# A change to a kernel

A Trainium2 kernel in Tile. Each change is traced through the code before it is run; then its result is given, and at the end why.

## The inputs

From the reference program:

~~~python
D_MODEL = 1024
BATCH = 1
SEQ = 128
DEPTH = 2
DEC_BATCH = 1
DEC_SEQ = 256
PAST_LEN = 128
GRID_W = 64
MIX_WIDTH = D_MODEL
A_WIDTH = MIX_WIDTH // 2
A_HEADS = 4
A_V_DIM = A_WIDTH // A_HEADS
A_QK_DIM = A_V_DIM // 2
B_WIDTH = MIX_WIDTH // 4
C_WIDTH = MIX_WIDTH - A_WIDTH - B_WIDTH
C_GROUPS = 4
C_GROUP_DIM = C_WIDTH // C_GROUPS
CHUNK = 128
CONV_W = 3
D_FF = 4 * D_MODEL
Q_BLOCK = 128
ROPE_BASE = 10000.0
ROPE_AXIS_DIM = A_QK_DIM // 2
IN_WIDTH = 3 * A_WIDTH + 3 * B_WIDTH + 2 * C_WIDTH
EPS = 1e-6
kernel_name = 'hybrid_diffattn_conv_chunkmlp_prefix_dit'
_drawn_inputs = setup_inputs
def setup_inputs(seed: int = 0) -> dict:
    key = jax.random.key(seed)
    ks = jax.random.split(key, 24)
    n = lambda k, s, sc: jax.random.normal(k, s, jnp.float32) * sc
    return {
        'x_prompt': n(ks[0], (BATCH, SEQ, D_MODEL), 1.0),
        'x_sample': n(ks[1], (DEC_BATCH, DEC_SEQ, D_MODEL), 1.0),
        'cache_k': n(ks[2], (DEC_BATCH, DEPTH, PAST_LEN, A_HEADS, 2 * A_QK_DIM), 1.0),
        'cache_v': n(ks[3], (DEC_BATCH, DEPTH, PAST_LEN, A_HEADS, A_V_DIM), 1.0),
        'c': n(ks[4], (DEC_BATCH, D_MODEL), 1.0),
        'c_ctx': n(ks[5], (D_MODEL,), 1.0),
        'w_mod': n(ks[6], (DEPTH, D_MODEL, 6 * D_MODEL), 0.5 * D_MODEL ** -0.5),
        'b_mod': n(ks[7], (DEPTH, 6 * D_MODEL), 0.02),
        'norm_mix': 1.0 + n(ks[8], (DEPTH, D_MODEL), 0.02),
        'norm_mlp': 1.0 + n(ks[9], (DEPTH, D_MODEL), 0.02),
        'w_in': n(ks[10], (DEPTH, D_MODEL, IN_WIDTH), D_MODEL ** -0.5),
        'lam_q1': n(ks[11], (DEPTH, A_QK_DIM), 0.1),
        'lam_k1': n(ks[12], (DEPTH, A_QK_DIM), 0.1),
        'lam_q2': n(ks[13], (DEPTH, A_QK_DIM), 0.1),
        'lam_k2': n(ks[14], (DEPTH, A_QK_DIM), 0.1),
        'subln': 1.0 + n(ks[15], (DEPTH, A_V_DIM), 0.02),
        'conv_w': n(ks[16], (DEPTH, CONV_W, B_WIDTH), CONV_W ** -0.5),
        'conv_b': n(ks[17], (DEPTH, B_WIDTH), 0.02),
        'w_s': n(ks[18], (DEPTH, C_GROUPS, CHUNK, CHUNK), CHUNK ** -0.5),
        'b_s': 1.0 + n(ks[19], (DEPTH, C_GROUPS, CHUNK), 0.02),
        'w_out': n(ks[20], (DEPTH, MIX_WIDTH, D_MODEL), MIX_WIDTH ** -0.5),
        'w_up': n(ks[21], (DEPTH, D_MODEL, D_FF), D_MODEL ** -0.5),
        'w_down': n(ks[22], (DEPTH, D_FF, D_MODEL), D_FF ** -0.5),
        'norm_final': 1.0 + n(ks[23], (D_MODEL,), 0.02),
    }
def setup_inputs(seed=0):
    import zlib
    import numpy as np
    out = dict(_drawn_inputs(seed))
    spreads = {}
    factors = {'norm_mix': 2.843,
     'norm_mlp': 4.576,
     'lam_q1': 6.32,
     'lam_k1': 6.1,
     'lam_q2': 7.442,
     'lam_k2': 8.0,
     'subln': 64.0,
     'conv_b': 24.869,
     'b_s': 25.344,
     'norm_final': 8.447,
     'cache_k': 8.0,
     'cache_v': 8.0}
    for name, (base, spread) in spreads.items():
        noise = np.random.default_rng([zlib.crc32(name.encode()), seed]).standard_normal(out[name].shape)
        drawn = base * np.exp(spread * noise) if base else spread * noise
        out[name] = __import__('jax').numpy.asarray(drawn.astype(out[name].dtype))
    for name, factor in factors.items():
        out[name] = (out[name] * factor).astype(out[name].dtype)
    return out
~~~

## The kernel

This version passes the check below.

~~~python
import heapq
import math
from contextlib import ExitStack
import concourse.bass as bass
import concourse.tile as tile
from concourse import mybir
from concourse._compat import with_exitstack
F32 = mybir.dt.float32
F32R = mybir.dt.float32r
AF = mybir.ActivationFunctionType
ALU = mybir.AluOpType
AX = mybir.AxisListType
P = 128
DM = 1024
KT = DM // P
DEPTH = 2
TP = 128
TS = 256
T = TP + TS
NH = 4
GRID_W = 64
EPS = 1e-6
FT = 4 * DM // P
HALF = FT // 2
NPRE = (3, 2)
PARTS = 4
WAIT = {
    "sums_up": (8, 7),
    "sums_down": (5, 0),
    "hid0": (1, 1),
    "hid1": (3, 3),
    "later": (4, 4),
    "later2": (4, 6),
    "spread": (2, 0),
    "final": (4, 3, 3, 3),
    "rstd": (3, 9),
    "at0": (1, 1),
    "at1": (2, 1),
    "at2": (3, 3),
    "at3": (2, 2),
    "at4": (5, 5),
    "at5": (1, 3),
    "at6": (4, 2),
    "at7": (2, 2),
    "at8": (2, 2),
    "at9": (2, 2),
    "at10": (3, 4),
    "at11": (1, 1),
    "at12": (1, 1),
    "k0": (1, 1),
    "k1": (5, 5),
    "k2": (1, 3),
    "q0": (1, 1),
    "q1": (5, 6),
    "q2": (1, 2),
    "fh0": (14, 14),
    "fh1": (2, 5),
    "fh2": (2, 2),
    "fh3": (5, 5),
    "cv0": (1, 3),
    "cv1": (2, 2),
    "cv2": (2, 3),
    "cm0": (1, 1),
    "sy": (2, 2),
    "normed": (3, 3),
    "wait_normed": (1, 12),
    "mix": (4, 4),
    "heads": (4, 1),
    "mods": (5, 0),
    "mods0": (2, 0),
    "sums": (7, 0),
    "sums0": (58, 0),
    "unit0": (24, 24),
    "head": (24, 24),
    "late": (0, 5),
    "unit": (8, 8),
}
GROUPS = ((0, 0, TP), (1, TP, T))
S_BMOD, S_NMIX, S_NMLP, S_SUBLN, S_CW, S_CB = 0, 48, 56, 64, 65, 71
S_LAYER = 73
S_FINAL = DEPTH * S_LAYER
S_ALL = S_FINAL + KT
Q0, K0, V0, GB0, GC0, XI0, U0, VS0 = 0, 512, 1024, 1536, 1792, 2048, 2304, 2560
TE = T + 2
@with_exitstack
def dit_kernel(ctx, tc, xT, cT, wmod, wmodT, wall, ck, cv, ws, lam, bs_in, small, rope, ident_in, yT, kT_out, v_out):
    nc = tc.nc
    const = ctx.enter_context(tc.tile_pool(name="const", bufs=1))
    wpool = ctx.enter_context(tc.tile_pool(name="wpool", bufs=1))
    work = ctx.enter_context(tc.tile_pool(name="work", bufs=2))
    ps = ctx.enter_context(tc.tile_pool(name="ps", bufs=1, space=bass.MemoryType.PSUM))
    ET = mybir.EngineType
    ctx.enter_context(tc.manual_schedule(engines={ET.PE, ET.Activation, ET.DVE, ET.Pool}))
    mm = nc.tensor.matmul
    ahead = wpool.tile([P, 1024], F32, tag="raw", name="raw", bufs=6)
    nc.sync.dma_start(ahead, wmod[0, 0])
    c_sb = const.tile([P, KT, 2], F32, name="c_sb")
    nc.sync.dma_start(c_sb, cT)
    ident = const.tile([P, P], F32, name="ident")
    x = const.tile([P, KT, T], F32, name="x")
    sm = const.tile([P, S_ALL], F32, name="sm")
    bs = const.tile([P, DEPTH, 2, P], F32, name="bs")
    rp = const.tile([P, 2, TS], F32, name="rp")
    ones_d = const.tile([P, P], F32, name="ones_d")
    nc.vector.memset(ones_d, 1.0 / DM)
    sel = const.tile([P, 2], F32, name="sel")
    sh = const.tile([P, KT, 32], F32, name="sh")
    nc.vector.memset(sh, 0.0)
    nc.scalar.preload_act_table_set("natural_log_exp_and_others")
    sct = const.tile([P, KT, 32], F32, name="sct")
    nc.vector.memset(sct, 0.0)
    se = const.tile([P, KT, 2], F32, name="se")
    nc.scalar.activation(se, c_sb, AF.Exp, scale=-1.0)
    nc.vector.tensor_scalar_add(se, se, 1.0)
    nc.vector.reciprocal(se, se)
    nc.vector.tensor_mul(sct[:, :, 0:2], c_sb, se)
    queue = []
    clock = [0, 0]
    def start(gen, delay=0):
        clock[1] += 1
        heapq.heappush(queue, (clock[0] + delay, clock[1], gen))
    def step():
        _, _, gen = heapq.heappop(queue)
        wait = next(gen, None)
        if wait is not None:
            start(gen, wait)
    def go(gen):
        wait = next(gen, None)
        if wait is not None:
            start(gen, wait)
    def tick(n=1):
        for _ in range(n):
            clock[0] += 1
            while queue and queue[0][0] <= clock[0]:
                step()
    def drain():
        while queue:
            clock[0] = max(clock[0], queue[0][0])
            step()
    def once(f, *args):
        f(*args)
        yield from ()
    def steps(gen, n, every):
        for i in range(n):
            next(gen, None)
            if i < n - 1:
                yield every
    ready = []
    state = {"chunk": 0}
    def raw_chunk(src):
        r = wpool.tile([P, 1024], F32, tag="raw", name="raw", bufs=6)
        nc.sync.dma_start(r, src)
        return r
    def refill(r=None):
        i = state["chunk"]
        if i == wall.shape[0]:
            return
        state["chunk"] = i + 1
        if r is None:
            r = raw_chunk(wall[i])
        hi = wpool.tile([P, 1024], F32R, tag="whi", name="whi", bufs=4)
        lo = wpool.tile([P, 1024], F32R, tag="wlo", name="wlo", bufs=4)
        ready.append((hi, lo))
        nc.scalar.copy(hi, r)
        yield 2
        nc.vector.tensor_sub(lo, r, hi.bitcast(F32))
    def chunk():
        return ready.pop(0)
    def acc_tile(name="acc"):
        return ps.tile([P, 512], F32, tag="acc", name=name, bufs=4)
    def misc_tile(name="misc"):
        return ps.tile([P, 512], F32, tag="misc", name=name, bufs=3)
    def temp(name):
        return work.tile([P, T], F32, name=name, tag="tA", bufs=4)
    def mm3(out, w, a, wsl, asl, first, last):
        (wh, wl), (ah, al) = w, a
        mm(out, wh[wsl], ah[asl], start=first, stop=False)
        mm(out, wh[wsl], al[asl], start=False, stop=False)
        mm(out, wl[wsl], ah[asl], start=False, stop=last)
    modv = [const.tile([P, 6, KT, 2], F32, name=f"modv{d}") for d in range(DEPTH)]
    amix = [const.tile([P, KT, 2], F32, name=f"amix{d}") for d in range(DEPTH)]
    amlp = [const.tile([P, KT, 2], F32, name=f"amlp{d}") for d in range(DEPTH)]
    def mod_done(d, v, base, dts=slice(0, KT)):
        def column(o):
            c = sm[:, d * S_LAYER + o + dts.start : d * S_LAYER + o + dts.stop]
            return c.unsqueeze(2).to_broadcast([P, dts.stop - dts.start, 2])
        nc.vector.tensor_add(modv[d][:, v, dts], base[:, dts], column(S_BMOD + v * KT))
        if v in (1, 4):
            nc.vector.scalar_tensor_tensor(
                (amix if v == 1 else amlp)[d][:, dts],
                modv[d][:, v, dts],
                1.0,
                column(S_NMIX if v == 1 else S_NMLP),
                ALU.add,
                ALU.mult,
            )
    def mod_products():
        for i, (d, v) in enumerate(MOD_PE):
            pm = ps.tile([P, 256], F32, tag="mod", name="pm", bufs=1)
            tr = work.tile([P, KT, 32], F32, name="tr", tag="rtmp", bufs=1)
            n = per = PARTS if i == 0 else 1
            width = 256 // n
            for f in range(n):
                own = slice(f * width, f * width + width)
                for q in range(KT // per):
                    w = ahead if (i, f, q) == (0, 0, 0) else raw_chunk(wmod[i, f * KT // per + q])
                    for k in range(per):
                        kt = q * per + k
                        for j in range(4):
                            mm(
                                pm[32 * j : 32 * j + 32, own],
                                sct[:, kt, :],
                                w[:, (4 * k + j) * width : (4 * k + j + 1) * width],
                                start=(kt == 0),
                                stop=(kt == KT - 1),
                            )
                    yield
                dts = slice(f * KT // n, (f + 1) * KT // n)
                nc.vector.transpose(tr[:, dts].rearrange("p a b -> p (a b)"), pm[:, own])
                mod_done(d, v, tr[:, :, 0:2], dts)
                yield
    hh = const.tile([P, KT, TE], F32R, name="hh")
    hl = const.tile([P, KT, TE], F32R, name="hl")
    cb = const.tile([P, 2, DM], F32, name="cb")
    rows = const.tile([P, 256], F32R, name="rows")
    pick = const.tile([P, 4, 2], F32R, name="pick")
    def spread_silu():
        part = work.tile([P, 2, KT, 32], F32, name="part", tag="e")
        hr = work.tile([P, KT, 2], F32R, name="hr", bufs=1)
        nc.gpsimd.memset(part[:, 0], 0.0)
        nc.scalar.copy(hr, sct[:, :, 0:2])
        nc.vector.tensor_copy(part[:, 0, :, 0:2], hr.bitcast(F32))
        nc.vector.tensor_sub(part[:, 0, :, 2:4], sct[:, :, 0:2], hr.bitcast(F32))
        nc.vector.transpose(*(part[:, i].rearrange("p a b -> p (a b)") for i in (1, 0)))
        nc.scalar.copy(rows, part[:, 1].rearrange("p a b -> p (a b)"))
        ident4 = ident.rearrange("p (j g) -> p j g", j=4)
        nc.vector.tensor_add(pick, ident4[:, :, 0:2], ident4[:, :, 2:4])
        nc.vector.reduce_sum(sel, ident.rearrange("p (j g) -> p g j", j=4)[:, 0:2], axis=AX.X)
        yield
        for g in range(2):
            out = cb[:, g].rearrange("p (k j c) -> p j k c", k=KT, j=4)
            for j in (0, 2):
                pb = misc_tile("pb")
                for i in range(2):
                    mm(pb[:, 256 * i : 256 * i + 256], pick[:, j + i, g : g + 1].to_broadcast([P, P]), rows, start=True, stop=True)
                nc.scalar.copy(out[:, j : j + 2], pb.rearrange("p (j k c) -> p j k c", j=2, k=KT))
                yield
    def mod_sums():
        for i, (d, v) in enumerate(MOD_DVE):
            mr = work.tile([P, KT, 2], F32, name="mr", bufs=2)
            for dt in range(KT):
                w = raw_chunk(wmodT[i, dt])
                for g in range(2):
                    junk = work.tile([P, DM], mybir.dt.bfloat16, name="junk", bufs=1)
                    nc.vector.scalar_tensor_tensor(
                        junk, w, 1.0, cb[:, g], ALU.mult, ALU.mult, accum_out=mr[:, dt, g : g + 1]
                    )
                    if (dt, g) == (KT - 1, 1):
                        mod_done(d, v, mr)
                    yield
    products = mod_products()
    sums = mod_sums()
    stat = {}
    def stat_tile(dt, eng=nc.gpsimd):
        sq = temp("sq")
        nc.scalar.activation(sq, x[:, dt, :], AF.Square)
        if dt == 0:
            stat["sq0"] = sq
        elif dt == 1:
            stat["acc"] = work.tile([P, T], F32, name="sacc", bufs=1)
            nc.vector.scalar_tensor_tensor(stat["acc"], stat["sq0"], 8.0 * EPS, sq, ALU.add, ALU.add)
        else:
            eng.tensor_add(stat["acc"], stat["acc"], sq)
    def rsqrt_refined(y, a, ms):
        nc.vector.tensor_mul(a, y, y)
        nc.vector.scalar_tensor_tensor(a, a, -0.5, ms, ALU.mult, ALU.mult)
        nc.vector.scalar_tensor_tensor(y, a, 1.5, y, ALU.add, ALU.mult)
    def rstd_of_x():
        pm = misc_tile("pstat")
        mm(pm[:, 0:T], ones_d, stat["acc"], start=True, stop=True)
        y = stat["rstd"] = work.tile([P, T], F32, name="rstd", bufs=1)
        yield 2
        nc.scalar.activation(y, pm[:, 0:T], AF.Ln)
        nc.scalar.activation(y, y, AF.Exp, scale=-0.5)
        yield 2
        a = work.tile([P, T], F32, name="rtmp", tag="rtmp", bufs=1)
        rsqrt_refined(y, a, pm[:, 0:T])
    def normed(scale, shift, every):
        def times(dt):
            t = temp("t")
            for g, a, b in GROUPS:
                nc.vector.scalar_tensor_tensor(
                    t[:, a:b], x[:, dt, a:b], scale[:, dt, g : g + 1], stat["rstd"][:, a:b], ALU.mult, ALU.mult
                )
            return t
        t = times(0)
        for dt in range(KT):
            for g, a, b in GROUPS:
                nc.scalar.activation(hh[:, dt, a:b], t[:, a:b], AF.Identity, bias=shift[:, dt, g : g + 1])
            ahead = times(dt + 1) if dt + 1 < KT else None
            for g, a, b in GROUPS:
                nc.vector.scalar_tensor_tensor(
                    hl[:, dt, a:b], t[:, a:b], shift[:, dt, g : g + 1], hh[:, dt, a:b].bitcast(F32),
                    ALU.add, ALU.subtract,
                )
            t = ahead
            if dt + 1 < KT:
                yield every
    def scaled_high(dt, scale):
        for g, a, b in GROUPS:
            nc.scalar.activation(hh[:, dt, a:b], x[:, dt, a:b], AF.Identity, scale=scale[:, dt, g : g + 1])
    def scaled_low(dt, scale):
        for g, a, b in GROUPS:
            nc.vector.scalar_tensor_tensor(
                hl[:, dt, a:b], x[:, dt, a:b], scale[:, dt, g : g + 1], hh[:, dt, a:b].bitcast(F32),
                ALU.mult, ALU.subtract,
            )
    def shift_columns(shift):
        nc.scalar.copy(hh[:, :, T:TE], shift)
        nc.vector.tensor_sub(hl[:, :, T:TE], shift, hh[:, :, T:TE].bitcast(F32))
    def residual(dt, pacc, gate):
        for g, a, b in GROUPS:
            nc.vector.scalar_tensor_tensor(
                x[:, dt, a:b], pacc[:, a:b], gate[:, dt, g : g + 1], x[:, dt, a:b], ALU.mult, ALU.add
            )
    def final_scale(dt, cols=slice(0, T)):
        xs = x[:, dt, cols]
        nc.scalar.activation(xs, xs, AF.Identity, scale=sm[:, S_FINAL + dt : S_FINAL + dt + 1])
    def finish_x(dt, pacc, gate, scale, last=False):
        residual(dt, pacc, gate)
        if scale is not None:
            yield 1
            scaled_high(dt, scale)
            yield 1
            scaled_low(dt, scale)
            stat_tile(dt)
        elif last:
            yield 1
            stat_tile(dt)
            final_scale(dt)
    def proj_tiles(a, n=1, cols=T, name="acc", order=tuple(range(KT)), later=0, make=acc_tile):
        w = [chunk() for _ in range(n)]
        pt = [make(name) for _ in range(n)]
        for i0, kt in enumerate(order):
            for i in range(n):
                mm3(pt[i][:, 0:cols], w[i], a, (slice(None), slice(kt * P, kt * P + P)),
                    (slice(None), kt, slice(0, cols)), i0 == 0, i0 == KT - 1)
                tick()
        for _ in range(n):
            start(refill(), later) if later else go(refill())
        return pt if n > 1 else pt[0]
    def proj_tokens(a, width):
        n = 512 // width
        acc = [acc_tile("nat") for _ in range(-(-3 // n))]
        out = [acc[i // n][:, i % n * width : (i % n + 1) * width] for i in range(3)]
        per = 1024 // width
        for c in range(KT // per):
            wh, wl = chunk()
            for i in range(per):
                kt = c * per + i
                cols = slice(i * width, i * width + width)
                for tt in range(T // P):
                    ah = a[0][:, kt, tt * P : tt * P + P]
                    al = a[1][:, kt, tt * P : tt * P + P]
                    o = out[tt]
                    mm(o, ah, wh[:, cols], start=(kt == 0 and tt % n == 0), stop=False)
                    mm(o, ah, wl[:, cols], start=False, stop=False)
                    mm(o, al, wh[:, cols], start=False, stop=(kt == KT - 1 and (tt % n == n - 1 or tt == 2)))
                    if width == 512 or tt < 2:
                        tick(1 if tt < 2 else 2)
            go(refill())
        return out
    def shift_products(raws, bias, t0, t1):
        n = t1 - t0
        pb = misc_tile("psh")
        for r in range(2):
            for j in range(4):
                kt = 4 * r + j
                mm(pb[32 * j : 32 * j + 32, 0 : n * P], sh[:, kt, :], raws[:, t0:t1, kt * P : kt * P + P],
                   start=(r == 0), stop=(r == 1))
        yield 2
        sb = work.tile([P, 512], F32, name="shb", tag="e")
        nc.scalar.copy(sb[:, 0 : n * P], pb[:, 0 : n * P])
        yield 2
        po = misc_tile("psb")
        for i in range(n):
            mm(po[:, 2 * i : 2 * i + 2], sb[:, i * P : i * P + P], sel, start=True, stop=True)
        yield 2
        nc.vector.tensor_copy(bias[:, t0:t1], po[:, 0 : 2 * n].rearrange("p (i g) -> p i g", g=2))
    z = const.tile([P, T + 3], F32, name="z")
    nc.gpsimd.memset(z, 0.0)
    ZSEG = ((0, TP, 1), (TP, T, 2))
    KSEG = ((0, 0, TP, 0), (1, TP, T, 2 * TP))
    neg_lam = const.tile([P, DEPTH], F32, name="neg_lam")
    subg = const.tile([P, DEPTH], F32, name="subg")
    def lambdas(d):
        li = 0.8 - 0.6 * math.exp(-0.3 * d)
        lv = work.tile([P, 4, 64], F32, name="lv", tag="e")
        nc.sync.dma_start(lv, lam[d])
        yield 2
        pr = work.tile([P, 2, 64], F32, name="lpr", bufs=1)
        nc.vector.tensor_mul(pr, lv[:, 0::2, :], lv[:, 1::2, :])
        s2 = work.tile([P, 2], F32, name="ls", bufs=1)
        nc.vector.reduce_sum(s2, pr, axis=AX.X)
        nc.scalar.activation(s2, s2, AF.Exp)
        yield 1
        nc.vector.tensor_sub(neg_lam[:, d : d + 1], s2[:, 1:2], s2[:, 0:1])
        nc.vector.tensor_scalar_add(neg_lam[:, d : d + 1], neg_lam[:, d : d + 1], -li)
        s = d * S_LAYER + S_SUBLN
        nc.vector.tensor_scalar_mul(subg[:, d : d + 1], sm[:, s : s + 1], 1.0 - li)
    for d in range(DEPTH):
        lay = d * S_LAYER
        wt = {name: waits[d] for name, waits in WAIT.items() if len(waits) == DEPTH}
        a = (hh, hl)
        bias = work.tile([P, 2 * NPRE[d], 2], F32, name=f"bias{d}", bufs=1)
        def evict(i):
            h = i // 2
            if i % 2 == 0:
                for g, s0, s1, off in KSEG:
                    nc.vector.tensor_mul(k_t[:, h, off : off + s1 - s0], pre[i][:, s0:s1], stat["rstd"][:, s0:s1])
            else:
                nc.vector.scalar_tensor_tensor(
                    q_t[:, h], pre[i][:, 0:T], 0.125, stat["rstd"], ALU.mult, ALU.mult
                )
        def mixer_tiles():
            mix = wpool.tile([P, HALF * T], F32, tag="hidL", name="mix")
            return (
                mix[:, 0:1152].rearrange("p (h t) -> p h t", h=3),
                mix[:, 1152:2688].rearrange("p (h t) -> p h t", h=3),
                mix[:, 2688:4224].rearrange("p (n c) -> p n c", n=3),
                mix[:, 4224:4736],
                mix[:, 4736:5248].rearrange("p (g t) -> p g t", g=NH),
                mix[:, 5248:6016].rearrange("p (n c) -> p n c", n=3),
            )
        if d == 0:
            raws = wpool.tile([P, 2 * NPRE[d], 1024], F32, tag="hidH", name="raws")
            w2 = [refill(raws[:, i]) for i in range(2 * NPRE[d])]
            spread = spread_silu()
            def load_raw(i):
                nc.sync.dma_start(raws[:, i], wall[i])
            def split(i):
                next(w2[i])
                next(w2[i], None)
            def scaled(dt):
                scaled_high(dt, amix[d])
                scaled_low(dt, amix[d])
            def load_x(dt):
                nc.sync.dma_start(x[:, dt], xT[:, dt])
            next(products)
            nc.sync.dma_start(sm, small)
            next(products)
            load_raw(0)
            load_x(0)
            load_x(1)
            for i in range(1, 4):
                load_raw(i)
            nc.sync.dma_start(ident, ident_in)
            next(w2[0])
            next(products)
            next(w2[0], None)
            for dt in range(2):
                scaled(dt)
            for i in range(1, 4):
                split(i)
            pre = [acc_tile("pkq") for _ in range(4)]
            w4 = [chunk() for _ in range(4)]
            def pre_step(j, kt):
                mm3(pre[j][:, 0:T], w4[j], a, (slice(None), slice(kt * P, kt * P + P)),
                    (slice(None), kt, slice(0, T)), kt == 0, kt == KT - 1)
                tick()
            for f in range(PARTS - 1):
                for s in range(8):
                    pre_step(s // 2, 2 * f + s % 2)
                    if s in ((5, 6), (0, 2), (0, 1))[f]:
                        next(products)
                for dt in (2 * f + 2, 2 * f + 3):
                    load_x(dt)
                if f == PARTS - 2:
                    for i in (4, 5):
                        load_raw(i)
                next(products)
                for dt in (2 * f + 2, 2 * f + 3):
                    scaled(dt)
                for dt in (2 * f, 2 * f + 1):
                    stat_tile(dt, eng=nc.vector)
                if f == 0:
                    next(spread)
            for dt in (KT - 2, KT - 1):
                stat_tile(dt, eng=nc.vector)
            def shifted():
                yield from steps(products, KT + 1, 2)
                nc.vector.tensor_copy(sh[:, :, 0:2], modv[0][:, 0])
                yield wt["wait_normed"]
                yield from normed(amix[d], modv[d][:, 0], wt["normed"])
            start(shifted(), 1)
            start(steps(spread, 4, 3), wt["spread"])
            start(rstd_of_x(), wt["rstd"])
            q_t, k_t, v_t, cv_t, wsT, vsn = mixer_tiles()
            for k in (4, 5):
                start(w2[k], 4 * k - 14)
            for i in range(4):
                start(once(evict, i), 10 + i)
            for j in range(4):
                for kt in (KT - 2, KT - 1):
                    pre_step(j, kt)
            for _ in range(2):
                start(refill(), wt["later2"])
            for i in (4, 5):
                pre.append(proj_tiles(a, 1, T, "pkq", later=wt["later"], make=misc_tile if i == 4 else acc_tile))
                evict(i)
        else:
            q_t, k_t, v_t, cv_t, wsT, vsn = mixer_tiles()
            start(rstd_of_x(), wt["rstd"])
            pre = proj_tiles(a, 2, TE, "pkq")
            def evict_all(i):
                nc.vector.tensor_copy(bias[:, i], pre[i][:, T:TE])
                evict(i)
            for i in range(2):
                start(once(evict_all, i), 1 + i)
            def norm_part():
                yield wt["wait_normed"]
                yield from normed(amix[d], modv[d][:, 0], wt["normed"])
            start(norm_part())
            for i in (2, 3):
                pre.append(proj_tiles(a, 1, TE, "pkq", later=wt["later"]))
                evict_all(i)
        def split_y(i, yf):
            nc.scalar.copy(y[:, 0, i], yf)
            yield wt["sy"]
            nc.vector.tensor_sub(y[:, 1, i], yf, y[:, 0, i].bitcast(F32))
        LO, HI = slice(0, 64), slice(64, 128)
        parts = {}
        def rope_apply(t):
            rt = work.tile([P, 2, TS], F32, name="rt", tag="rope", bufs=1)
            s, t1 = rt[:, 0], rt[:, 1]
            nc.vector.stream_shuffle(s, t, [(i + 16) % 32 for i in range(32)])
            nc.gpsimd.tensor_mul(t1, t, rp[:, 0])
            nc.gpsimd.tensor_mul(s, s, rp[:, 1])
            nc.gpsimd.tensor_add(t, t1, s)
        def keys(h):
            k = k_t[:, h % 3]
            nc.sync.dma_start(k[:, TP : 2 * TP], ck[d, h])
            nc.sync.dma_start(kT_out[d, h], k[:, 0:TP])
            yield wt["k0"]
            rope_apply(k[:, 2 * TP :])
            yield wt["k1"]
            kh = work.tile([P, 2, T], F32R, name="kh")
            kl = work.tile([P, T], F32R, name="kl")
            parts[h] = [kh, kl]
            for c, own in enumerate((LO, HI)):
                nc.scalar.copy(kh[own, c], k[own, TP:])
            yield wt["k2"]
            for c, (own, other) in enumerate(((LO, HI), (HI, LO))):
                nc.scalar.copy(kh[other, c], k[own, TP:])
                nc.vector.tensor_sub(kl[own], k[own, TP:], kh[own, c].bitcast(F32))
        def queries(h):
            q = q_t[:, h % 3]
            yield wt["q0"]
            rope_apply(q[:, TP:T])
            yield wt["q1"]
            qs = work.tile([P, 2, TS], F32R, name="qs")
            parts[h].append(qs)
            for c, own in enumerate((LO, HI)):
                nc.scalar.copy(qs[own, c], q[own, TP:T])
            yield wt["q2"]
            for c, (own, other) in enumerate(((LO, HI), (HI, LO))):
                nc.vector.tensor_sub(qs[other, c], q[own, TP:T], qs[own, c].bitcast(F32))
        def first_heads():
            for h in range(NPRE[d]):
                if h != 1:
                    if d == 0:
                        yield from shift_products(raws, bias, 2 * h, 2 * h + 4 - h)
                    qb = bias[:, 2 * h + 1 : 2 * h + 4 - h : 2]
                    nc.vector.tensor_scalar_mul(qb, qb, 0.125)
                if h == 2:
                    yield wt["fh0"]
                for g, s0, s1, off in KSEG:
                    kk = k_t[:, h, off : off + s1 - s0]
                    nc.scalar.activation(kk, kk, AF.Identity, bias=bias[:, 2 * h, g : g + 1])
                go(keys(h))
                yield wt["fh1"]
                for g, s0, s1, off in KSEG:
                    qq = q_t[:, h, s0:s1]
                    nc.scalar.activation(qq, qq, AF.Identity, bias=bias[:, 2 * h + 1, g : g + 1])
                yield wt["fh2"]
                go(queries(h))
                yield wt["fh3"]
        def later_heads():
            for h in range(NPRE[d], NH):
                pk = proj_tiles(a, name="pk")
                for g, s0, s1, off in KSEG:
                    nc.scalar.copy(k_t[:, h % 3, off : off + s1 - s0], pk[:, s0:s1])
                go(keys(h))
                pq = proj_tiles(a, name="pq")
                nc.scalar.mul(q_t[:, h % 3], pq[:, 0:T], 0.125)
                go(queries(h))
        at_tiles = {}
        def attention(h, u):
            nk = TP if u == 0 else T
            kh, kl, qs = parts[h]
            sc = [misc_tile("sc") for c in range(2)]
            for c in range(2):
                r = slice(64 * c, 64 * c + 64)
                if u == 0:
                    mm(sc[c][:, 0:TP], q_t[r, h % 3, 0:TP], k_t[r, h % 3, 0:TP], start=True, stop=True)
                else:
                    cols = slice((u - 1) * P, u * P)
                    mm(sc[c][:, 0:T], qs[:, c, cols], kh[:, c], start=True, stop=False)
                    mm(sc[c][:, 0:T], qs[r, c, cols], kl[r], start=False, stop=True)
            yield wt["at0"]
            nm = work.tile([P, 2], F32, name="nm")
            for c in range(2):
                nc.vector.tensor_reduce(nm[:, c : c + 1], sc[c][:, 0:nk], AX.X, ALU.max, negate=True)
            yield wt["at1"]
            e = work.tile([P, 2, T], F32, name="e", tag="e")
            s = work.tile([P, 2], F32, name="s")
            for c in range(2):
                nc.scalar.activation(
                    e[:, c, 0:nk], sc[c][:, 0:nk], AF.Exp, bias=nm[:, c : c + 1], accum_out=s[:, c : c + 1]
                )
            yield wt["at2"]
            nc.vector.reciprocal(s, s)
            nc.vector.tensor_scalar_mul(s[:, 1:2], s[:, 1:2], neg_lam[:, d : d + 1])
            nc.scalar.mul(e[:, 1, 0:nk], e[:, 1, 0:nk], s[:, 1:2])
            yield wt["at3"]
            nc.vector.scalar_tensor_tensor(e[:, 0, 0:nk], e[:, 0, 0:nk], s[:, 0:1], e[:, 1, 0:nk], ALU.mult, ALU.add)
            yield wt["at4"]
            pt = misc_tile("pt")
            for j in range(nk // P):
                nc.tensor.transpose(pt[:, j * P : j * P + P], e[:, 0, j * P : j * P + P], ident)
            yield wt["at5"]
            if u == 0:
                at_tiles[h] = (
                    work.tile([P, P], F32, name="atp"),
                    work.tile([P, 3, TS], F32, name="ats"),
                )
            atp, ats = at_tiles[h]
            if u == 0:
                nc.scalar.copy(atp, pt[:, 0:P])
            else:
                nc.scalar.copy(ats[:, :, (u - 1) * P : u * P], pt[:, 0:T].rearrange("p (j q) -> p j q", j=3))
            if u < 2:
                return
            yield wt["at6"]
            cols = slice(h * P, h * P + P)
            po = acc_tile("po")
            tiles = [(0, ((atp, v_t[:, 0, cols]),))]
            for i in range(2):
                vals = (cv_t[:, cols], v_t[:, 1, cols], v_t[:, 2, cols])
                tiles.append((i + 1, tuple((ats[:, j, i * P : i * P + P], vv) for j, vv in enumerate(vals))))
            for i, pairs in tiles:
                for j, (at, vv) in enumerate(pairs):
                    mm(po[:, i * P : i * P + P], at, vv, start=(j == 0), stop=(j == len(pairs) - 1))
            yield wt["at7"]
            o = work.tile([P, 3, P], F32, name="o", bufs=1)
            ms = work.tile([P, 3], F32, name="ms", bufs=1)
            for i in range(3):
                nc.scalar.activation(o[:, i], po[:, i * P : i * P + P], AF.Square, accum_out=ms[:, i : i + 1])
            yield wt["at8"]
            nc.vector.tensor_scalar(ms, ms, 1.0 / P, EPS, ALU.mult, ALU.add)
            r = work.tile([P, 3], F32, name="r", bufs=1)
            nc.scalar.activation(r, ms, AF.Ln)
            nc.scalar.activation(r, r, AF.Exp, scale=-0.5)
            yield wt["at9"]
            ra = work.tile([P, 3], F32, name="ra", bufs=1)
            rsqrt_refined(r, ra, ms)
            nc.vector.tensor_mul(
                o, po[:, 0:T].rearrange("p (i c) -> p i c", i=3), r.unsqueeze(2).to_broadcast([P, 3, P])
            )
            yield wt["at10"]
            pt = acc_tile("pot")
            for i in range(3):
                nc.tensor.transpose(pt[:, i * P : i * P + P], o[:, i], ident)
            yield wt["at11"]
            g = subg[:, d : d + 1]
            nc.scalar.activation(y[:, 0, h], pt[:, 0:T], AF.Identity, scale=g)
            yield wt["at12"]
            nc.vector.scalar_tensor_tensor(
                y[:, 1, h], pt[:, 0:T], g, y[:, 0, h].bitcast(F32), ALU.mult, ALU.subtract
            )
        def conv_input(ct, gc, px, cz):
            for s0, s1, off in ZSEG:
                nc.vector.tensor_mul(z[:, s0 + off : s1 + off], px[:, s0:s1], gc[:, s0:s1])
            yield wt["cv0"]
            w = lambda i: sm[:, lay + S_CW + 2 * i + ct : lay + S_CW + 2 * i + ct + 1]
            b = sm[:, lay + S_CB + ct : lay + S_CB + ct + 1]
            nc.scalar.activation(cz, z[:, 0 : T + 1], AF.Identity, bias=b, scale=w(0))
            yield wt["cv1"]
            for i in (1, 2):
                nc.vector.scalar_tensor_tensor(cz, z[:, i : T + 1 + i], w(i), cz, ALU.mult, ALU.add)
        def conv_output(ct, pb, cz):
            yf = temp("yf")
            for s0, s1, off in ZSEG:
                nc.vector.tensor_mul(yf[:, s0:s1], pb[:, s0:s1], cz[:, s0 + off - 1 : s1 + off - 1])
            yield wt["cv2"]
            yield from split_y(NH + ct, yf)
        def conv(ct):
            pg = proj_tiles(a, name="pgc")
            gc = work.tile([P, T], F32, name="gc", tag="tB", bufs=2)
            nc.scalar.copy(gc, pg[:, 0:T])
            px = proj_tiles(a, name="pxi")
            cz = work.tile([P, T + 1], F32, name="cz", tag="tB", bufs=2)
            go(conv_input(ct, gc, px, cz))
            pb = proj_tiles(a, name="pgb")
            go(conv_output(ct, pb, cz))
        def chunk_mix(ct, mx):
            pm = misc_tile("pmix")
            for g2 in range(2):
                g = 2 * ct + g2
                for i in range(3):
                    mm(pm[64 * g2 : 64 * g2 + 64, i * P : i * P + P], vsn[:, i, 64 * g : 64 * g + 64], wsT[:, g, :],
                       start=True, stop=True)
            yield wt["cm0"]
            nc.vector.tensor_add(
                mx, pm[:, 0:T].rearrange("p (a b) -> p a b", a=3),
                bs[:, d, ct].unsqueeze(1).to_broadcast([P, 3, P]),
            )
        def chunk_mlp(ct):
            mx = work.tile([P, 3, P], F32, name="mx", tag="tB", bufs=2)
            start(chunk_mix(ct, mx), wt["mix"])
            pu = proj_tiles(a, name="pu")
            yf = temp("yf")
            nc.vector.tensor_mul(yf, pu[:, 0:T], mx.rearrange("p a b -> p (a b)"))
            start(split_y(NH + 2 + ct, yf), 1)
        if d == 0:
            nc.sync.dma_start(rp, rope)
        nc.sync.dma_start(cv_t, cv[d])
        nc.sync.dma_start(wsT, ws[d])
        start(first_heads(), wt["heads"])
        if d == 0:
            nc.sync.dma_start(bs, bs_in)
            for i in range(DEPTH):
                start(lambdas(i), 4 + 4 * i)
            start(steps(products, 3 * KT + 3, wt["mods"]), wt["mods0"])
            start(steps(sums, 2 * KT, wt["sums"]), wt["sums0"])
        def units(h):
            for u in range(3):
                go(attention(h, u))
                yield wt["unit"]
        for h in range(NH):
            start(units(h), wt["unit0"] + wt["head"] * h + (wt["late"] if h > 1 else 0))
        nat = proj_tokens(a, 512)
        for i, pt in enumerate(nat):
            nc.scalar.copy(v_t[:, i, :], pt)
        nc.sync.dma_start(v_out[d], v_t[:, 0, :])
        y = wpool.tile([P, 2, KT, T], F32R, tag="hidH", name="y")
        if d == 0:
            conv(0)
        later_heads()
        for ct in range(1 - d, 2):
            conv(ct)
        nat = proj_tokens(a, 256)
        for i, pt in enumerate(nat):
            nc.scalar.copy(vsn[:, i, :], pt)
        for ct in range(2):
            chunk_mlp(ct)
        shift_columns(modv[d][:, 3])
        ya = (y[:, 0], y[:, 1])
        for i0 in range(0, KT, 2):
            outs = proj_tiles(ya, 2, T, "po2", (4, 5, 6, 0, 1, 2, 7, 3))
            for i in range(2):
                go(finish_x(i0 + i, outs[i], modv[d][:, 2], amlp[d]))
        if d == 1:
            start(steps(sums, 2 * KT, wt["sums_up"]), 2)
        for f in range(2):
            if d == 0:
                start(steps(sums, 16, wt["sums_up"]), 2)
            ah = wpool.tile([P, HALF, T], F32R, tag="hidH", name="ah")
            al = wpool.tile([P, HALF, T], F32R, tag="hidL", name="al")
            def hidden(i, pt, wait=0):
                if wait:
                    yield wait
                r = temp("relu")
                ub = work.tile([P, 2], F32, name="ub")
                nc.vector.tensor_copy(ub, pt[:, T:TE])
                nc.vector.tensor_mul(r, pt[:, 0:T], stat["rstd"])
                yield wt["hid0"]
                for g, s0, s1 in GROUPS:
                    nc.scalar.activation(r[:, s0:s1], r[:, s0:s1], AF.Relu, bias=ub[:, g : g + 1])
                nc.scalar.activation(r, r, AF.Square)
                nc.scalar.copy(ah[:, i], r)
                yield wt["hid1"]
                nc.vector.tensor_sub(al[:, i], r, ah[:, i].bitcast(F32))
            if f == 0:
                pts = proj_tiles(a, 2, TE, "pup")
                go(rstd_of_x())
                for i, pt in enumerate(pts):
                    go(hidden(i, pt, 5 + 2 * i))
            for i in range(2 - 2 * f, HALF):
                go(hidden(i, proj_tiles(a, 1, TE, "pup")))
            last = f == 1 and d + 1 == DEPTH
            if f == 1 and not last:
                shift_columns(modv[d + 1][:, 0])
            if d == 0:
                start(steps(sums, 24, wt["sums_down"]), 2)
            def down(pt, w, c, cols):
                for k in range(8):
                    kt = c * 8 + k
                    mm3(pt[:, cols], w, (ah, al), (slice(None), slice(k * P, k * P + P)),
                        (slice(None), kt, cols), kt == 0, kt == HALF - 1)
                    tick()
            for dt in range(KT - 1 if last else KT):
                pt = acc_tile("pdn")
                for c in range(2):
                    down(pt, chunk(), c, slice(0, T))
                    go(refill())
                go(finish_x(dt, pt, modv[d][:, 5], amix[d + 1] if f == 1 and not last else None, last))
    gate = modv[DEPTH - 1][:, 5]
    y = work.tile([P, T], F32, name="rstd", bufs=1)
    newton = work.tile([P, T], F32, name="rtmp", tag="rtmp", bufs=1)
    def finish_part(dt, group, pt):
        g, a, b = group
        cols = slice(a, b)
        nc.vector.scalar_tensor_tensor(
            x[:, dt, cols], pt[:, cols], gate[:, dt, g : g + 1], x[:, dt, cols], ALU.mult, ALU.add
        )
        yield 1
        sq = temp("sq")
        nc.scalar.activation(sq[:, cols], x[:, dt, cols], AF.Square)
        yield wf[0]
        pm = misc_tile("pstat")
        mm(pm[:, cols], ones_d, stat["acc"][:, cols], start=True, stop=False)
        mm(pm[:, cols], ones_d, sq[:, cols], start=False, stop=True)
        yield wf[1]
        nc.scalar.activation(y[:, cols], pm[:, cols], AF.Ln)
        nc.scalar.activation(y[:, cols], y[:, cols], AF.Exp, scale=-0.5)
        final_scale(dt, cols)
        yield wf[2]
        rsqrt_refined(y[:, cols], newton[:, cols], pm[:, cols])
        for k in range(0, KT, 2):
            eng = nc.gpsimd if k == 4 else nc.vector
            xs = x[:, k : k + 2, cols]
            eng.tensor_mul(xs, xs, y[:, cols].unsqueeze(1).to_broadcast([P, 2, b - a]))
            nc.sync.dma_start(yT[k : k + 2, :, cols].rearrange("k p t -> p k t"), xs)
            yield wf[3]
    w = [chunk() for _ in range(2)]
    wf = WAIT["final"]
    for group in reversed(GROUPS):
        pt = acc_tile("pdn")
        for c in range(2):
            down(pt, w[c], c, slice(*group[1:]))
        go(finish_part(KT - 1, group, pt))
    drain()
MOD_PE = ((0, 1), (0, 0), (0, 2), (0, 3), (0, 4))
MOD_DVE = ((0, 5), (1, 1), (1, 0), (1, 2), (1, 3), (1, 4), (1, 5))
_OUTS = [((KT, P, T), "float32"), ((DEPTH, NH, P, TP), "float32"), ((DEPTH, TP, 512), "float32")]
def _tiles(w, cols):
    import numpy as np
    return np.ascontiguousarray(w[:, cols : cols + P].reshape(KT, P, P).transpose(1, 0, 2)).reshape(P, 1024)
def _pack(inp):
    import numpy as np
    A = {k: np.asarray(v) for k, v in inp.items()}
    xt = np.concatenate([A["x_prompt"][0], A["x_sample"][0]], 0).T
    out = {"xT": xt.reshape(KT, P, T).transpose(1, 0, 2)}
    out["cT"] = np.stack([A["c_ctx"], A["c"][0]], 1).reshape(KT, P, 2).transpose(1, 0, 2)
    wm = A["w_mod"].reshape(DEPTH, KT, P, 6, KT, 4, 32)
    mods = [wm[d, :, :, v].transpose(0, 1, 3, 2, 4).reshape(KT, P, 1024) for d, v in MOD_PE]
    d, v = MOD_PE[0]
    first = wm[d, :, :, v].reshape(KT // PARTS, PARTS, P, PARTS, KT // PARTS, 4, 32).transpose(3, 0, 2, 1, 5, 4, 6)
    mods[0] = first.reshape(KT, P, 1024)
    out["wmod"] = np.stack(mods)
    wm = A["w_mod"].reshape(DEPTH, DM, 6, KT, P)
    out["wmodT"] = np.stack([wm[d, :, v].transpose(1, 2, 0) for d, v in MOD_DVE])
    chunks = []
    for d in range(DEPTH):
        w = A["w_in"][d]
        kq = [_tiles(w, base + h * P) for h in range(NH) for base in (K0, Q0)]
        wv = w[:, V0 : V0 + 512].reshape(4, 2, P, 512).transpose(0, 2, 1, 3)
        convs = [[_tiles(w, base + ct * P) for base in (GC0, XI0, GB0)] for ct in range(2)]
        n = 2 * NPRE[d]
        chunks += kq[:n] + list(wv.reshape(4, P, 1024))
        if d == 0:
            chunks += convs[0] + kq[n:] + convs[1]
        else:
            chunks += kq[n:] + convs[0] + convs[1]
        wv = w[:, VS0 : VS0 + 256].reshape(2, 4, P, 256).transpose(0, 2, 1, 3)
        chunks += list(wv.reshape(2, P, 1024))
        for ct in range(2):
            chunks.append(_tiles(w, U0 + ct * P))
        for i in range(KT):
            chunks.append(_tiles(A["w_out"][d], i * P))
        for f in range(2):
            for i in range(HALF):
                chunks.append(_tiles(A["w_up"][d], (f * HALF + i) * P))
            for dt in range(KT):
                for c in range(2):
                    r0 = f * 2048 + c * 1024
                    chunks.append(_tiles(A["w_down"][d][r0 : r0 + 1024], dt * P))
    out["wall"] = np.stack(chunks)
    out["ck"] = A["cache_k"][0].transpose(0, 2, 3, 1)
    out["cv"] = A["cache_v"][0].reshape(DEPTH, P, 512)
    out["ws"] = A["w_s"].transpose(0, 3, 1, 2)
    small = np.zeros((P, S_ALL), np.float32)
    lam = np.stack([A[n] for n in ("lam_q1", "lam_k1", "lam_q2", "lam_k2")], 1)
    out["lam"] = np.broadcast_to(lam[:, None], (DEPTH, P, 4, 64))
    out["bs"] = np.repeat(A["b_s"].reshape(DEPTH, 2, 2, P), 64, 2).transpose(2, 0, 1, 3)
    col = lambda v: v.reshape(-1, P).T
    for d in range(DEPTH):
        o = d * S_LAYER
        small[:, o + S_BMOD : o + S_BMOD + 48] = col(A["b_mod"][d])
        small[:, o + S_NMIX : o + S_NMIX + 8] = col(A["norm_mix"][d])
        small[:, o + S_NMLP : o + S_NMLP + 8] = col(A["norm_mlp"][d])
        small[:, o + S_SUBLN] = A["subln"][d]
        small[:, o + S_CW : o + S_CW + 6] = col(A["conv_w"][d])
        small[:, o + S_CB : o + S_CB + 2] = col(A["conv_b"][d])
    small[:, S_FINAL:] = col(A["norm_final"])
    out["small"] = small
    inv = (10000.0 ** (-np.arange(0, 32, 2, dtype=np.float32) / np.float32(32))).astype(np.float32)
    tok = np.arange(TS)
    ang = np.stack([(tok // GRID_W).astype(np.float32)[None] * inv[:, None],
                    (tok % GRID_W).astype(np.float32)[None] * inv[:, None]])
    cos, sin = np.cos(ang), np.sin(ang)
    cs = np.stack([cos, cos], 1).reshape(64, TS)
    sn = np.stack([-sin, sin], 1).reshape(64, TS)
    out["rope"] = np.stack([np.tile(cs, (2, 1)), np.tile(sn, (2, 1))], 1).astype(np.float32)
    out["ident"] = np.eye(P, dtype=np.float32)
    return {k: np.ascontiguousarray(v) for k, v in out.items()}
def kernel(**inputs):
    import numpy as np
    import concourse.bacc as bacc
    from concourse.bass_utils import run_bass_kernel_spmd
    packed = _pack(inputs)
    nc = bacc.Bacc("TRN2", target_bir_lowering=False, num_devices=1)
    arrays, args = {}, []
    for name, a in packed.items():
        arrays[f"in_{name}_dram"] = a
        args.append(nc.dram_tensor(f"in_{name}_dram", a.shape, mybir.dt.from_np(a.dtype), kind="ExternalInput").ap())
    for i, (shape, dtype) in enumerate(_OUTS):
        args.append(nc.dram_tensor(f"out_{i}_dram", shape, mybir.dt.from_np(np.dtype(dtype)), kind="ExternalOutput").ap())
    with tile.TileContext(nc) as tc:
        dit_kernel(tc, *args)
    r = run_bass_kernel_spmd(nc, [arrays], core_ids=[0]).results[0]
    y = r["out_0_dram"].reshape(DM, T).T
    y_prompt = np.ascontiguousarray(y[:TP])[None]
    y_sample = np.ascontiguousarray(y[TP:])[None]
    new_k = np.ascontiguousarray(r["out_1_dram"].transpose(0, 3, 1, 2))[None]
    new_v = r["out_2_dram"].reshape(1, DEPTH, TP, NH, P)
    return y_prompt, y_sample, new_k, new_v
~~~

## The check

Each version is built for the chip and then run in the instruction-level simulator with its race detector on. The run must end, and the outputs must be finite and agree with the reference within bounds. A version can fail by a data race, a semaphore race, a deadlock, NaN or inf, wrong values, a read of memory that it has not written, or a refusal by the build. The simulator fills memory that was never written with NaN and refuses most reads of bytes that still belong to an earlier tile. Tile gives a tile its slot at its first write; tiles of one tag take their slots in the order in which the code first writes them, while other ready work may be reordered; a deadlock over slots is found when the kernel is built.

## Change 1, to the kernel above

~~~diff
--- before.py
+++ after.py
@@ -22,7 +22,7 @@
 EPS = 1e-6
 FT = 4 * DM // P
 HALF = FT // 2
-NPRE = (3, 2)
+NPRE = (3, 3)
 PARTS = 4
 WAIT = {
     "sums_up": (8, 7),
@@ -53,7 +53,7 @@
     "q0": (1, 1),
     "q1": (5, 6),
     "q2": (1, 2),
-    "fh0": (14, 14),
+    "fh0": (14, 20),
     "fh1": (2, 5),
     "fh2": (2, 2),
     "fh3": (5, 5),
@@ -63,7 +63,7 @@
     "cm0": (1, 1),
     "sy": (2, 2),
     "normed": (3, 3),
-    "wait_normed": (1, 12),
+    "wait_normed": (1, 28),
     "mix": (4, 4),
     "heads": (4, 1),
     "mods": (5, 0),
@@ -521,7 +521,7 @@
                 yield wt["wait_normed"]
                 yield from normed(amix[d], modv[d][:, 0], wt["normed"])
             start(norm_part())
-            for i in (2, 3):
+            for i in range(2, 2 * NPRE[d]):
                 pre.append(proj_tiles(a, 1, TE, "pkq", later=wt["later"]))
                 evict_all(i)
         def split_y(i, yf):
@@ -744,11 +744,9 @@
             nc.scalar.copy(v_t[:, i, :], pt)
         nc.sync.dma_start(v_out[d], v_t[:, 0, :])
         y = wpool.tile([P, 2, KT, T], F32R, tag="hidH", name="y")
-        if d == 0:
-            conv(0)
+        conv(0)
         later_heads()
-        for ct in range(1 - d, 2):
-            conv(ct)
+        conv(1)
         nat = proj_tokens(a, 256)
         for i, pt in enumerate(nat):
             nc.scalar.copy(vsn[:, i, :], pt)
@@ -869,10 +867,7 @@
         convs = [[_tiles(w, base + ct * P) for base in (GC0, XI0, GB0)] for ct in range(2)]
         n = 2 * NPRE[d]
         chunks += kq[:n] + list(wv.reshape(4, P, 1024))
-        if d == 0:
-            chunks += convs[0] + kq[n:] + convs[1]
-        else:
-            chunks += kq[n:] + convs[0] + convs[1]
+        chunks += convs[0] + kq[n:] + convs[1]
         wv = w[:, VS0 : VS0 + 256].reshape(2, 4, P, 256).transpose(0, 2, 1, 3)
         chunks += list(wv.reshape(2, P, 1024))
         for ct in range(2):
@@ -920,7 +915,7 @@
     import concourse.bacc as bacc
     from concourse.bass_utils import run_bass_kernel_spmd
     packed = _pack(inputs)
-    nc = bacc.Bacc("TRN2", target_bir_lowering=False, num_devices=1)
+    nc = bacc.Bacc("TRN2", target_bir_lowering=False, num_devices=1, dynamic_dma_scratch_size=4096)
     arrays, args = {}, []
     for name, a in packed.items():
         arrays[f"in_{name}_dram"] = a
~~~

### Trace

**Step 1. The diff, hunk by hunk.**
- `NPRE = (3, 3)`: layer 1 precomputes three heads. Touched: `bias1` becomes [128, 6, 2], six `pkq` tiles of tag `acc` (4 slots), `q_t`/`k_t` index 2.
- `"fh0": (14, 20)`: delay before head 2 in `first_heads`, layer 1.
- `"wait_normed": (1, 28)`: delay before `normed` rewrites `hh`/`hl`, layer 1.
- `range(2, 2 * NPRE[d])`: layer 1 single projections run for i = 2..5.
- `conv(0)`, `later_heads()`, `conv(1)` in both layers: layer 1's order changes; one later head, not two.
- `_pack`: layer 1's chunk order.
- `dynamic_dma_scratch_size=4096`: a builder setting for the scratch.

**Step 2. Chunk order.** Is each weight consumed where it is packed? Code in layer 1: six pre tiles, four V chunks, conv 0 (GC, XI, GB), K3, Q3, conv 1. Pack: `kq[:6]`, `wv`, `convs[0] + kq[n:] + convs[1]`. These agree, and the total per layer stays the same.

**Step 3. `acc` slots in the pre phase.** Let layer 1 start at clock 0. `proj_tiles(a, 2, TE)` takes 16 ticks. `rstd_of_x` runs at 9, 11, 13, so `stat["rstd"]` is refined before the evictions at 17 and 18. The i = 2 tile covers 16..24, i = 3 ends at 32, i = 4 at 40, i = 5 at 48. The i = 4 tile is first written at 32 and is the fifth tile; the readers of pre[0] were all emitted at 17. Each later tile is evicted right after its loop. No slot waits on a later instruction.

**Step 4. `normed` against the pre products.** Does it overwrite scaled `hh` too early? `norm_part` fires at 17 and resumes at 17 + 28 = 45. The i = 5 loop issues kt at 40 + kt, so kt = 0..4 are issued before the tick to 45, where dt = 0 is rewritten. dt = 1 comes at 48, after kt = 7. Then dt = k is written at 45 + 3k and `proj_tokens` reads kt = k at 48 + 4k: k = 1 is 48 against 52, k = 7 is 66 against 76. The new delay fits.

**Step 5. Bias slices.** h = 0 takes `bias[:, 1:4:2]`, entries 1 and 3. h = 2 takes `5:6:2`, entry 5, written by `evict_all(5)`. Key bias entry 4 comes from `evict_all(4)`. All are in range and written.

**Step 6. Keys and queries, layer 1.** Reset the clock to 0 at the start of `proj_tokens(a, 512)`. `first_heads` starts at 1. Head 0: keys 1, queries 8. Head 1: keys 13, queries 20. Head 2: reached at 25, plus 20 gives 45. `kh` for head 2 is written at 45+1+5 = 51; its slot was head 0's, last read by the score matmuls of u = 2 at 24+16 = 40. `qs` for head 2 is written at 52+1+6 = 59 and finished at 61. Head 2's attention starts at 24+48+5 = 77, so its parts exist.
The fourth head: `proj_tokens` ends at 32, conv 0 at 56, pk at 64, pq at 72. `kh` for head 3 is written at 70; head 1's last score matmuls are at 64. `qs` is written at 79. `k_t[:, 0]` is rewritten at 64, after head 0's u = 0 read at 24. These close.

**Step 7. Convolution.** gc is ready at 40 and px at 48. `conv_input` finishes `cz` at 48+3+2 = 53, and `conv_output` reads it at 56. Good. `y` is created at 32 before any of its writers, the first of which comes from conv 0 at 56.

**Step 8. Does `y` get head 3 before the output projection reads it?** Moving a head into the pre phase takes 16 ticks out of the stretch that follows `start(units(h), ...)`, so this needs counting.
Main stream, layer 1: `proj_tokens` 512 has 4 ticks for each of 8 kt, ending at 32. conv 0 ends at 56, head 3 at 72, conv 1 at 96. `proj_tokens` 256 has 2 ticks per kt, ending at 112. Two `chunk_mlp` projections end at 128.
The output projection is `proj_tiles(ya, 2, T, "po2", (4, 5, 6, 0, 1, 2, 7, 3))`, two ticks per kt. Position 0 (kt 4) is issued at 128, position 3 (kt 0) at 134, position 7 (kt 3) at 142 for i = 0 and 143 for i = 1.
Head 3: `wt["unit0"] + wt["head"] * h + (wt["late"] if h > 1 else 0)` = 24 + 72 + 5 = 101. With `unit` 8, u = 2 runs at 117. Layer 1 waits at0..at6: 1+1+3+2+5+3+2 = 17, so `po` at 134. at7..at9 add 6, giving 140. at10 adds 4: `pot` at 144. at11: `y[:, 0, 3]` is written at 145. at12: `y[:, 1, 3]` at 146.
The matmuls at 142 and 143 are therefore emitted before both writes.

**Step 9. Check of that count against passing cases.** Layer 0 has `late` 0 and the same 128-tick stream. u = 2 is at 112, and at0..at12 sum to 1+2+3+2+5+1+4+2+2+2+3+1+1 = 29, so the low part is written at 141, one tick before 142. Old layer 1 had 32+32+48+16+16 = 144 ticks, so its read was at 158 against 146. Both clear the bound; only the new layer 1 misses, by four ticks. `late` stays at 5, and no line between drains the queue or adds ticks.

**Step 10. What the early read sees.** `y` has held its `hidH` slot since conv 0's write, so no missing allocation stops the build. Head 3's region of it is unwritten in layer 1. The preceding tile in that slot is layer 0's second `ah`, which covered those bytes. Tile forms no dependency of its own here on a write emitted afterwards; the later write is only ordered behind the read. The first `po2` pair thus reads bytes belonging to an earlier tile.

**Step 11. Other places.** Head 2's outputs land by 77+16+29 = 122, before its read at 138. kt 7 comes from `split_y`, started at 129 and finished by 131, before 140. Misc slots: `pmix` at 116 plus the two `sc` tiles at 117 make three; `pt` of the 101 unit is copied at 116. All DMAs are issued from `nc.sync`, and the Trainium skill on DMA says HWDGE has no SBUF descriptor ring, so the smaller scratch harms nothing printed.

**Step 12. Weighing.** The fault of step 8 is fixed by emission order and holds on every schedule. Nothing met earlier breaks. The forecast is that the run is stopped in layer 1's output projection, on a read of `y[:, :, 3]` while its bytes still hold the earlier hidden tile; wrong values would follow only if that read were allowed.

Verdict before the run: it reads memory that it has not written, or goes out of bounds (chance of passing: 4 in 100).

### Result

The version read memory that it had not written, or went out of bounds.

~~~text
RuntimeError: Attempt to read data for sbuf tensor y_5377 (id: 780) accessed memory that's potentially conflicting with
  - ah_3593 (line 766, id: 524)
~~~

## Trying a fix

Step 8 found this fault: tensor `y_5377` is layer 1's `y`, and `ah_3593` is the hidden tile whose bytes its head 3 region still holds. The repair must emit the write of tick 146 by tick 142; `late` is the one delay that layer 0 lacks.

~~~diff
--- before.py
+++ after.py
@@ -73,5 +73,5 @@
     "unit0": (24, 24),
     "head": (24, 24),
-    "late": (0, 5),
+    "late": (0, 0),
     "unit": (8, 8),
 }
~~~

Head 3 now starts at 96, its last unit at 112, and the low part lands at 141, before the read at 142. Heads 2 and 3 move five ticks earlier; their keys and queries are complete by 61 and 81. Misc tiles peak at two around `pmix`, and `acc` tiles at three beside the `po2` pair. The one-tick margin equals layer 0's. What remains is a fault that the stopped run hid, which the recount makes unlikely. Chance of passing: 91 in 100.

The patched version passed the check.

The pass confirms that ending layer 1's `late` brings head 3's last write of `y` before its read, and that no second fault lay behind it under the checker; the patched version was not run on a chip. The patch cures the fault and keeps every hunk of the change. It gives up the five-tick shift of heads 2 and 3 against heads 0 and 1, and the margin is one tick.

## Why change 1 failed

The rule comes from the check's text: most reads of bytes that still belong to an earlier tile are refused, this one among them, and a tile's slot is given at its first write, which does not fill the tile's other regions. In unrolled code without manual dependencies, a read waits only for a write that the code emitted before it.

Before the change, layer 1's two later heads, projected after `start(units(h), ...)`, kept the stream long enough for the last head. Only the tick counts put the write ahead of the read in the code. Tile orders the two as they are emitted, so before the change the read waited for the write, and after it the write waits for the read.

A chip would be harmed: by the code's order the products would use stale hidden values.

The trace in hindsight. The forecast was right. Step 8 decided it, and its counts hold on recount. Step 9 rightly compares layer 0 and the old layer 1, and step 10 names the kind of tile that the message then names.

Step 7 is false in "the first of which comes from conv 0 at 56": `conv_output` is called at 56, but `cv2` is 3 in layer 1, so the first write of `y` is at 59. Nothing rests on it.

The patched version keeps the three precomputed heads, the `wait_normed` of 28 and the smaller DMA scratch, so its pass agrees with steps 4 and 11, which found the delay and the scratch harmless.

To carry over. When a change shortens the main stream or lengthens a delay in a schedule driven by tick counts, recount the delayed writes of each slice of a shared tile against the first instruction that reads that slice, including the order in which the slices are read.
